# A change to a kernel

A Trainium2 kernel in raw Bass for eight cores. Each change is traced through the code before it is run; then its result is given, and at the end why.

## The inputs

From the reference program:

~~~python
D_MODEL = 1024
BATCH = 8
SEQ = 2048
DEPTH = 4
DEC_BATCH = 128
DEC_SEQ = 4
PAST_LEN = 16384
PAGE_SIZE = 128
N_AB = (DEPTH + 1) // 2
N_C = DEPTH // 2
D_POOL = D_MODEL // 2
POOL_WINDOWS = (2, 4, 8, 16)
N_POOL_GROUPS = len(POOL_WINDOWS)
POOL_GROUP = D_POOL // N_POOL_GROUPS
POOL_HIST = max(POOL_WINDOWS) - 1
D_GMLP = D_MODEL // 2
GMLP_CHUNK = 128
H_GMLP = 4
GMLP_HEAD = D_GMLP // H_GMLP
D_IN_AB = D_POOL + 2 * D_GMLP
D_MIX_AB = D_POOL + D_GMLP
D_CONV = D_MODEL
CONV_WIDTH = 31
CONV_HIST = CONV_WIDTH - 1
D_FF = 4 * D_MODEL
EPS = 1e-6
kernel_name = 'pool_gmlp_conformer_hybrid_step'
def setup_inputs(seed: int = 0) -> dict:
    key = jax.random.key(seed)
    ks = jax.random.split(key, 24)
    f32 = jnp.float32
    def nrm(k, shape, s):
        return s * jax.random.normal(k, shape, f32)
    return {
        'x_prompt': nrm(ks[0], (BATCH, SEQ, D_MODEL), 1.0),
        'x_sample': nrm(ks[1], (DEC_BATCH, DEC_SEQ, D_MODEL), 1.0),
        'state_pool': nrm(ks[2], (N_AB, DEC_BATCH, POOL_HIST, D_POOL), 1.0),
        'state_conv': nrm(ks[3], (N_C, DEC_BATCH, CONV_HIST, D_CONV), 0.5),
        'norm_mix': 1.0 + nrm(ks[4], (DEPTH, D_MODEL), 0.02),
        'norm_ffn': 1.0 + nrm(ks[5], (DEPTH, D_MODEL), 0.02),
        'norm_final': 1.0 + nrm(ks[6], (D_MODEL,), 0.02),
        'ab_w_in': nrm(ks[7], (N_AB, D_MODEL, D_IN_AB), D_MODEL ** -0.5),
        'ab_pool_w': nrm(ks[8], (N_AB, N_POOL_GROUPS, POOL_GROUP, POOL_GROUP), POOL_GROUP ** -0.5),
        'ab_pool_scale': 1.0 + nrm(ks[9], (N_AB, D_POOL), 0.02),
        'ab_ln_g': 1.0 + nrm(ks[10], (N_AB, D_GMLP), 0.02),
        'ab_ln_b': nrm(ks[11], (N_AB, D_GMLP), 0.02),
        'ab_ws': nrm(ks[12], (N_AB, H_GMLP, GMLP_CHUNK, GMLP_CHUNK), GMLP_CHUNK ** -0.5),
        'ab_bs': 1.0 + nrm(ks[13], (N_AB, H_GMLP, GMLP_CHUNK), 0.02),
        'ab_w_out': nrm(ks[14], (N_AB, D_MIX_AB, D_MODEL), D_MIX_AB ** -0.5),
        'c_w_pw1': nrm(ks[15], (N_C, D_MODEL, 2 * D_CONV), D_MODEL ** -0.5),
        'c_w_dw': nrm(ks[16], (N_C, CONV_WIDTH, D_CONV), CONV_WIDTH ** -0.5),
        'c_b_dw': nrm(ks[17], (N_C, D_CONV), 0.02),
        'c_ln_g': 1.0 + nrm(ks[18], (N_C, D_CONV), 0.02),
        'c_ln_b': nrm(ks[19], (N_C, D_CONV), 0.02),
        'c_w_pw2': nrm(ks[20], (N_C, D_CONV, D_MODEL), D_CONV ** -0.5),
        'ffn_w1': nrm(ks[21], (DEPTH, D_MODEL, D_FF), D_MODEL ** -0.5),
        'ffn_w2': nrm(ks[22], (DEPTH, D_FF, D_MODEL), D_FF ** -0.5),
    }
~~~

## The kernel

This version passes the check below. Parts that the changes do not touch are left out, as marked.

~~~python
import numpy as np
import concourse.bass as bass
import concourse.mybir as mybir
from concourse.bass_utils import run_bass_kernel_spmd
F32 = mybir.dt.float32
BF16 = mybir.dt.bfloat16
U8 = mybir.dt.uint8
AF = mybir.ActivationFunctionType
ALU = mybir.AluOpType
NCORES = 8
D = 1024
SEQ = 2048
NS = 64
NSEQ = 16
NTOK = SEQ + NS
# ... lines 16 to 19 left out
NB = 64
# ... lines 21 to 41 left out
    def up(self, key, by=1):
        self.n += by
        self.points[key] = self.n
        return self.sem, by
    def at(self, key):
        return self.sem, self.points.get(key, 0) if self.points.get("counting") else self.points[key]
# ... lines 48 to 51 left out
    def wait_ge(self, sem, val):
        if val > self.seen.get(sem.name, 0):
            self.seen[sem.name] = val
            self.e.wait_ge(sem, val)
# ... lines 56 to 64 left out
        before = self.freed.get(b)
# ... lines 66 to 71 left out
TILES = [Tile(512 * t, 512) for t in range(4)] + [Tile(SEQ, NS)]
def write_program(tables):
# ... lines 74 to 78 left out
    xT = din("xT", [D, NTOK])
    spT = din("spT", [2, 512, NSEQ, 15])
    sp_tm = din("sp_tm", [2, NSEQ, 15, 512])
    scP = din("scP", [2, 128, NB, 4, NSEQ])
    wP_d = din("wP", [2, 128, NB, ND * 8])
# ... lines 84 to 98 left out
    w_pw2_d = din("c_w_pw2", [2, D, D])
    w1_d = din("ffn_w1", [DEPTH, D, 4 * D])
    w2_d = din("ffn_w2", [DEPTH, 4 * D, D])
    yT = dout("yT", [D, NTOK])
    npp = dout("npp", [2, 512, 15])
    nps_old = dout("nps_old", [2, NSEQ, 11, 512])
    nps_new = dout("nps_new", [2, 512, NS])
    ncp = dout("ncp", [2, 128, 8, 32])
    ncs_old = dout("ncs_old", [2, NSEQ, 26, D])
    ncs_new = dout("ncs_new", [2, 128, 8, NS])
    gv = dout("gv", [2, NS, 512])
    PE, ACT, DVE, POOL, SP = (Engine(e) for e in (nc.tensor, nc.scalar, nc.vector, nc.gpsimd, nc.sync))
    def signal(name):
        return Signal(nc, name, tables.setdefault(name, {"counting": True}))
    d_const, d_blk = signal("d_const"), signal("d_blk")
    d_x = [signal("d_x%d" % i) for i in range(6)]
# ... lines 115 to 121 stand in the diff
    d_y = signal("d_y")
    ssum = signal("ssum")
    hacc, oacc = signal("hacc"), signal("oacc")
    vacc, aacc, uacc, macc, gacc, pacc, rsum = (signal(n) for n in ("vacc", "aacc", "uacc", "macc", "gacc", "pacc", "rsum"))
    sacc, cacc, conv, lsum, csum = (signal(n) for n in ("sacc", "cacc", "conv", "lsum", "csum"))
    squared, logged, rooted = signal("squared"), signal("logged"), signal("rooted")
    relued, vgelu, acopied, ugelu, vlog, vroot, pmixed = (
        signal(n) for n in ("relued", "vgelu", "acopied", "ugelu", "vlog", "vroot", "pmixed"))
    sigm, stgs, convw, convsq, meansq, silued, clog, croot = (
        signal(n) for n in ("sigm", "stgs", "convw", "convsq", "meansq", "silued", "clog", "croot"))
    warmed = signal("warmed")
    ready, added, normed, hid, xnew = (signal(n) for n in ("ready", "added", "normed", "hid", "xnew"))
    vstat, vnorm, pooledr, gpart, gated = (signal(n) for n in ("vstat", "vnorm", "pooledr", "gpart", "gated"))
    glu, built, cvcopy, cstat, cnorm, csamp = (signal(n) for n in ("glu", "built", "cvcopy", "cstat", "cnorm", "csamp"))
    halo, summed, zeroed = signal("halo"), signal("summed"), signal("zeroed")
    def sb(name, shape, dt=F32):
        return nc.alloc_sbuf_tensor(name, list(shape), dt)
    X = sb("X", [128, 8, NTOK])
    A = sb("A", [128, 8 * NTOK], BF16)
    Av = A[:].rearrange("p (c t) -> p c t", t=NTOK)
# ... lines 142 to 144 left out
    mean_b = sb("mean_b", [128, 128], BF16)
    blk8 = sb("blk8_sb", [128, 16, 8], BF16)
    eps_t, warm = sb("eps_t", [128, 1]), sb("warm", [128, 1])
    n_rt, s_rt = sb("n_rt", [128, 512]), sb("s_rt", [128, NS])
    WORKB = 40960
    work = sb("work", [128, WORKB], U8)
    psum = nc.alloc_psum_tensor("psum", [128, 8, 512], F32)
    banks = Banks()
# ... lines 153 to 183 left out
    pw2 = wview(0, [8, D], BF16)
    gluP = A[:, 0:NB * GC].rearrange("p (b s) -> p b s", s=GC)
    gsP = wview(16384, [NB, ND, NSEQ], BF16)
    gl, hs_s = wview(26624, [8, NS], F32), wview(28672, [8, NS], BF16)
    stg_s = wview(29696, [8, 4, NSEQ], BF16)
    sgs = [wview(30720 + 2048 * j, [512], F32) for j in range(2)]
    csv = wview(26624, [NB, NSEQ], F32)
# ... lines 191 to 196 left out
    Ds, rs_s = wview(20480, [8, NS], F32), wview(24576, [NS], F32)
    cvb_s, sqb_s = wview(22528, [8, NS], BF16), wview(23552, [8, NS], BF16)
# ... lines 199 to 207 left out
    PSS = 3
    def ps_mean(t):
        return 4 + 2 * (t % 2)
    def ps_sq(t):
        return 5 + 2 * (t % 2)
# ... lines 213 to 215 left out
    def late_norm(l):
        return AB_NORMS[l][4][0] if l % 2 == 0 else ("f", l, 1)
# ... lines 218 to 240 left out
    def norm_dst(key):
# ... lines 242 to 244 left out
        return Av[:, :, t.x0:t.x0 + t.n]
# ... lines 246 to 249 left out
    def x_ready(key, half=1):
        kind, l, t = key
        if kind == "f":
            return xnew.at(("p", l, t, 7))
        if kind == "y":
            return xnew.at(last_x(DEPTH, t))
        if l == 0:
            return d_x[half if t == 0 else t + 1].at("x")
        return xnew.at(last_x(l, t))
    def oct_(ap):
        return ap.rearrange("p (s q) -> p q s", q=8)
    def by8(ap):
        return ap.rearrange("p (q s) -> p q s", q=8)
    def smp(ap):
# ... lines 264 to 269 stand in the diff
    def last_x(l, t):
        return ("o", l - 1, 3, t, 7)
    def sp_program():
        xv = xT.rearrange("(c p) t -> p c t", p=128)
        for h in range(2):
            SP.e.dma_start(out=X[:, 4 * h:4 * h + 4, 0:512], in_=xv[:, 4 * h:4 * h + 4, 0:512]).then_inc(*d_x[h].up("x", 16))
        SP.e.dma_start(out=pcols[:], in_=pcols_d).then_inc(*d_const.up("pcols", 16))
# ... lines 277 to 300 left out
        for l in (1, 3):
            SP.wait_ge(*d_gl.at((l, "p")))
        SP.wait_ge(*d_old.at(3))
    def sp_ab_params(l):
        i = l // 2
        if l > 0:
            SP.wait_ge(*csum.at(("p", l - 1, 4, 7)))
        for dst, src in ((Cst, bs_d[i].partition_broadcast(128)), (maskT, maskT_d), (bdmask, bdmask_d),
                         (invcnt, invcnt_d)):
            SP.e.dma_start(out=dst, in_=src).then_inc(*d_abp.up(l, 16))
    def sp_ab(l):
        i = l // 2
        SP.e.dma_start(out=nps_old[i], in_=sp_tm[i, :, 4:15, :]).then_inc(*d_old.up(l, 16))
        SP.wait_ge(*vnorm.at((l, 3, 3)))
        SP.e.dma_start(out=lng_bc, in_=lng_d[i].partition_broadcast(128)).then_inc(*d_lnbc.up(l, 16))
        SP.e.dma_start(out=lnb_bc, in_=lnb_d[i].partition_broadcast(128)).then_inc(*d_lnbc.up(l, 16))
        SP.wait_ge(*acopied.at((l, 3, 3)))
        with nc.allow_non_contiguous_dma(reason="small rows of state and history"):
# ... lines 319 to 327 left out
        SP.e.dma_start(out=nps_new[i].rearrange("(c p) t -> p c t", p=128), in_=a_cmp).then_inc(*d_st.up((l, "s"), 16))
        SP.wait_ge(*vnorm.at((l, 4, "gv")))
        SP.e.dma_start(out=gv[i], in_=vf[:NS, 0, :]).then_inc(*d_gv.up(l, 16))
    def sp_c(l):
        i = l // 2
        SP.e.dma_start(out=ncs_old[i], in_=sc_tm[i, :, 4:30, :]).then_inc(*d_old.up(l, 16))
        SP.wait_ge(*glu.at((l, 4, 7)))
        SP.e.dma_start(out=ncs_new[i], in_=gl).then_inc(*d_gl.up((l, "s"), 16))
        SP.wait_ge(*stgs.at(l))
        SP.wait_ge(*zeroed.at((l, "new")))
        with nc.allow_non_contiguous_dma(reason="16 new columns"):
            for q in range(4):
                for ii in range(8):
                    SP.e.dma_start(out=gsP[q:128:8, ii:NB:8, 4, :],
# ... lines 342 to 350 stand in the diff
                SP.wait_ge(*cacc.at((l, 3, 7)))
            if blk == 32:
                for cc in range(8):
                    SP.wait_ge(*d_sh[cc][0].at((l, NSH - 1)))
# ... lines 355 to 360 stand in the diff
                for ii in range(8):
                    SP.e.dma_start(out=Ds[16 * ii:16 * ii + 16, :, 16 * r:16 * r + 16], in_=csv[r:128:8, ii:NB:8, :]
                                   ).then_inc(*d_sos.up(l, 16))
    def load(page, j, key, dst, src):
        POOL.e.dma_start(out=dst, in_=src).then_inc(*d_w[page][j].up(key, 16))
    def load_w1(l, q):
        p, wv = w1_page(l, q), w1_d[l].rearrange("(kc p) n -> p kc n", p=128)
# ... lines 368 to 373 left out
    def load_va(l, j):
        wv = w_in_d[l // 2].rearrange("(kc p) n -> p kc n", p=128)
        lo = 1024 if j == 0 else 0
        load(VA, j, (l, "va"), rview(VA, 4096 * j, 8, 512), wv[:, :, lo:lo + 512])
    def load_u(l):
        wv = w_in_d[l // 2].rearrange("(kc p) n -> p kc n", p=128)
        load(U, 0, (l, "u"), rview(U, 0, 8, 512), wv[:, :, 512:1024])
        load(U, 1, (l, "u"), rview(U, 4096, 4, 128), pool_w_d[l // 2].rearrange("g c d -> c g d"))
    def load_out(l):
        load(OUT, 0, (l, "out"), rview(OUT, 0, 8, D), w_out_d[l // 2].rearrange("(kc p) n -> p kc n", p=128))
    def load_pw1(l, j):
        load(PW1[j], 0, (l, "pw1"), rview(PW1[j], 0, 8, D),
             w_pw1_d[l // 2].rearrange("(kc p) n -> p kc n", p=128)[:, :, j * D:(j + 1) * D])
    def pool_program():
# ... lines 388 to 394 left out
        POOL.e.dma_start(out=blk8[:], in_=blk8_d.rearrange("p (c r) -> p c r", r=8)).then_inc(*d_blk.up("blk", 16))
        for l in range(DEPTH):
# ... lines 397 to 405 left out
            else:
                POOL.wait_ge(*silued.at((l, 3, 3)))
                load_w1(l, 0)
                POOL.wait_ge(*silued.at((l, 3, 5)))
                load_w2(l, 0)
                POOL.wait_ge(*silued.at((l, 3, 7)))
# ... lines 412 to 436 left out
    def pool_ws(l):
        i = l // 2
        if l > 0:
            POOL.wait_ge(*csum.at(("p", l - 1, 4, 7)))
        POOL.e.dma_start(out=wmT, in_=wsT_d[i].rearrange("h s t -> s h t")).then_inc(*d_ws.up(l, 16))
        POOL.e.dma_start(out=wmTs, in_=wsTs_d[i].rearrange("h s t -> s h t")).then_inc(*d_ws.up(l, 16))
    def pool_ab(l):
        if l > 0:
            POOL.wait_ge(*csum.at(("p", l - 1, 4, 7)))
        POOL.e.memset(a_ext[:, :, 0:15], 0.0).then_inc(*halo.up((l, 0)))
        for T in range(5):
# ... lines 448 to 451 left out
            for g in range(4):
# ... lines 453 to 464 left out
                for step in range(g + 1):
# ... lines 466 to 472 left out
                    POOL.e.tensor_tensor(out=sl(dst, lo, L), in0=sl(cur, lo, L), in1=sl(cur, lo - sh, L - sh), op=ALU.add
# ... lines 474 to 478 left out
    def shuffle_in(eng, j, l, c, i0, i1):
        eng.wait_ge(*glu.at((l, 3, c)))
# ... lines 481 to 484 left out
        POOL.e.dma_start(out=wPs[c % 2], in_=wP_d[l // 2, :, 8 * c:8 * c + 8, :]).then_inc(*d_wP[c % 2].up((l, c), 16))
    def pool_c(l):
# ... lines 487 to 489 left out
        POOL.wait_ge(*d_gv.at(l - 1))
        POOL.e.memset(gsP[:, :, 4, :], 0.0).then_inc(*zeroed.up((l, "new")))
        POOL.e.memset(gluP[:, :, 0:HALO], 0.0).then_inc(*zeroed.up((l, "halo")))
# ... lines 493 to 508 stand in the diff
        pe_norm(("a", 0, 0))
        for l in range(DEPTH):
            (pe_ab if l % 2 == 0 else pe_c)(l)
            pe_ffn(l)
    def pe_take(key, sig, point, b=None):
        b, before = banks.take(key, (sig, point), b)
        if before:
            PE.wait_ge(*before[0].at(before[1]))
        return b
    def pe_norm(key):
        n = TILES[key[2]].n
        b = pe_take(("n",) + key, logged, key)
        PE.wait_ge(*added.at(key))
        PE.e.matmul(psum[:, b, :n], lhsT=ones_b[:], rhs=norm_dst(key)[:, 0, :], start=True, stop=True).then_inc(*ssum.up(key))
    def mm8(out, lhs, rhs):
        for k in range(8):
            ins = PE.e.matmul(out, lhsT=lhs(k), rhs=rhs(k), start=(k == 0), stop=(k == 7), skip_group_check=True)
        return ins
    def pe_project(acc, key, w, ti):
        t = TILES[ti]
        for o in range(8):
            if ti < 4 or o == 0:
                b = pe_take(key + (o if ti < 4 else 7,), xnew, key + (o if ti < 4 else 7,))
            cols = psum[:, b, :] if ti < 4 else smp(psum[:, b, :])[:, o, :]
            ins = mm8(cols, lambda k: w[:, k, o * 128:(o + 1) * 128], lambda k: Av[:, k, t.x0:t.x0 + t.n])
            if ti < 4 or o == 7:
                ins.then_inc(*acc.up(key + (o,)))
    def pe_ffn(l):
        def hidden(q, ti):
            t, p, key = TILES[ti], w1_page(l, q), ffn_norm(l, q, ti)
            w1 = rview(p, 0, 8, 1024)
# ... lines 540 to 545 stand in the diff
                if ti < 4 or j == 0:
                    b = pe_take(("h", l, q, ti, j if ti < 4 else 7), hid, (l, q, ti, j if ti < 4 else 7))
                if j % 4 == 0:
                    PE.wait_ge(*d_w[p][j // 4].at((l, "w1", q)))
                    PE.wait_ge(*normed.at(("f", l, ti, 7)))
                cols = psum[:, b, :] if ti < 4 else smp(psum[:, b, :])[:, j, :]
                ins = mm8(cols, lambda k: w1[:, k, j * 128:(j + 1) * 128], lambda k: Av[:, k, t.x0:t.x0 + t.n])
                if ti < 4 or j == 7:
                    ins.then_inc(*hacc.up((l, q, ti, j)))
        def outer(q, ti, key=None):
# ... lines 556 to 560 left out
            for o in range(8):
                if key and o == 5:
                    pe_norm(key)
                point = ("o", l, q, ti, o if ti < 4 else 7)
                if ti < 4 or o == 0:
                    b = pe_take(point, xnew, point)
                cols = psum[:, b, :] if ti < 4 else smp(psum[:, b, :])[:, o, :]
                ins = mm8(cols, lambda k: w2[:, k, o * 128:(o + 1) * 128], lambda k: hb[:, k, :t.n])
                if ti < 4 or o == 7:
                    ins.then_inc(*oacc.up(point))
# ... lines 571 to 580 left out
        if l == DEPTH - 1:
            pe_norm(("y", l, 3))
            pe_norm(("y", l, 4))
    def pe_ab_gate(l, T):
        PE.wait_ge(*vnorm.at((l, T, 3 if T < 4 else "z")))
        for hd in range(4):
            if T < 4:
                b = pe_take(("g", l, T, hd), gpart, (l, T, hd))
                for k2 in range(4):
                    ins = PE.e.matmul(psum[:, b, 128 * k2:128 * k2 + 128], lhsT=zb[:, k2, hd * 128:(hd + 1) * 128],
                                      rhs=wmT[:, hd, :], start=(k2 == 0), stop=(k2 == 3), skip_group_check=True)
                ins.then_inc(*gacc.up((l, T, hd)))
# ... lines 593 to 595 left out
            ins = PE.e.matmul(smp(psum[:, b, :])[:, hd, :], lhsT=zb[:NS, 0, hd * 128:(hd + 1) * 128], rhs=wmTs[:, hd, :],
                              start=(hd == 0), stop=(hd == 3), skip_group_check=True)
            if hd == 3:
                ins.then_inc(*gacc.up((l, 4, 3)))
    def pe_ab_mix(l, T):
        t, pw = TILES[T], rview(U, 4096, 4, 128)
        PE.wait_ge(*d_w[U][1].at((l, "u")))
        for g in range(4):
# ... lines 604 to 606 left out
            ins = PE.e.matmul(psum[:, b, :] if T < 4 else smp(psum[:, b, :])[:, g, :], lhsT=pw[:, g, :],
                              rhs=Av[:, g, t.x0:t.x0 + t.n], start=True, stop=True, skip_group_check=True)
            ins.then_inc(*macc.up((l, T, g)))
    def pe_ab(l):
        w_v, w_a, w_u = rview(VA, 0, 8, 512), rview(VA, 4096, 8, 512), rview(U, 0, 8, 512)
        def four(acc, name, freed, T, w, mix=False):
            t = TILES[T]
            for c in range(4):
                if mix and c == 2 and T < 4:
                    pe_ab_mix(l, T - 1)
                if T < 4:
                    b = pe_take((name, l, T, c), freed, (l, T, c))
                elif c == 0:
                    b = pe_take((name, l, 4, 3), freed, (l, "cmp") if freed is acopied else (l, 4, 3))
                cols = psum[:, b, :] if T < 4 else smp(psum[:, b, :])[:, c, :]
                ins = mm8(cols, lambda k: w[:, k, c * 128:(c + 1) * 128], lambda k: Av[:, k, t.x0:t.x0 + t.n])
                if T < 4 or c == 3:
                    ins.then_inc(*acc.up((l, T, c)))
            if mix and T == 4:
                pe_ab_mix(l, 3)
        def proj(ti, key=None):
# ... lines 628 to 659 left out
    def pe_c(l):
        w_c, w_s = rview(PW1[0], 0, 8, D), rview(PW1[1], 0, 8, D)
        for ti in MIXT:
            t, h = TILES[ti], norm_dst(("c", l, ti))
            for c in range(8):
                if ti in C_NORM and c == 5:
                    pe_norm(("c", l, C_NORM[ti]))
                if ti < 4:
                    b1 = pe_take(("c", l, ti, c), glu, (l, ti, c) if ti < 3 else (l, "new", c))
                    b2 = pe_take(("s", l, ti, c), sigm, (l, ti, c))
                elif c == 0:
                    b1 = pe_take(("c", l, 4, 7), glu, (l, 4, 7))
                    b2 = pe_take(("s", l, 4, 7), sigm, (l, 4, 7))
# ... lines 673 to 677 left out
                ins = mm8(o2, lambda k: w_s[:, k, c * 128:(c + 1) * 128], lambda k: h[:, k, :])
                if ti < 4 or c == 7:
                    ins.then_inc(*sacc.up((l, ti, c)))
                ins = mm8(o1, lambda k: w_c[:, k, c * 128:(c + 1) * 128], lambda k: h[:, k, :])
                if ti < 4 or c == 7:
                    ins.then_inc(*cacc.up((l, ti, c)))
        def sums(c, pair):
            for t in pair:
                if c == 0:
                    pe_take(("lm", l, t), cnorm, (l, t, 3, "mean"), ps_mean(t))
                    pe_take(("lq", l, t), cstat, (l, t), ps_sq(t))
                PE.wait_ge(*cvcopy.at((l, t, c)))
                PE.e.matmul(psum[:, ps_mean(t), :], lhsT=mean_b[:], rhs=cvb[t % 2], start=(c == 0), stop=(c == 7),
                            skip_group_check=True)
                PE.wait_ge(*convsq.at((l, t, c)))
                PE.e.matmul(psum[:, ps_sq(t), :], lhsT=mean_b[:], rhs=sqb[t % 2], start=(c == 0), stop=(c == 7),
                            skip_group_check=True).then_inc(*lsum.up((l, t, c)))
        PE.wait_ge(*zeroed.at((l, "halo")))
        PE.wait_ge(*d_hc.at(l))
        PE.wait_ge(*d_shs.at(l))
        for blk in range(NB):
            c = blk // 8
            if blk % 8 == 0:
                PE.wait_ge(*d_sh[c][0].at((l, NSH - 1)))
# ... lines 702 to 719 stand in the diff
        def group(t, o, b=None):
            b = pe_take(("p", l, t, o), xnew, ("p", l, t, o), b)
# ... lines 722 to 755 stand in the diff
        act_squares(("a", 0, 0), 1)
        act_root(("a", 0, 0))
        for l in range(DEPTH):
            (act_ab if l % 2 == 0 else act_c)(l)
            act_ffn(l)
    def act_squares(key, half):
        t = TILES[key[2]]
        lo, hi = (4 * half, 4 * half + 4) if t.n == 512 else (0, 8)
        if half and t.n < 512:
            return
        ACT.wait_ge(*x_ready(key, half))
# ... lines 767 to 770 left out
    def act_log(key):
# ... lines 772 to 775 left out
        ACT.e.activation(out=norm_rt(key)[:, :n], in_=psum[:, banks.of[("n",) + key], :n], func=AF.Ln, scale=1.0 / D,
# ... lines 777 to 783 left out
    def act_ffn(l):
        evictions = [(q, ti, j) for q in range(4) for ti in range(5) for j in (range(8) if ti < 4 else [7])]
        for n, (q, ti, j) in enumerate(evictions):
# ... lines 787 to 789 left out
                ACT.wait_ge(*gated.at((l, 3, 3)))
            if n >= 2:
                ACT.wait_ge(*hid.at((l,) + evictions[n - 2]))
            ACT.e.activation(out=rbs[n % 2], in_=psum[:, banks.of["h", l, q, ti, j], :], func=AF.Relu
# ... lines 794 to 800 stand in the diff
                    act_squares(key, 0)
                if j == 1 or ti == 4:
                    act_squares(key, 1)
                if j == 7:
# ... lines 805 to 811 left out
    def act_ab_mix(l, T):
        t = TILES[T]
        for g in range(4):
            ACT.wait_ge(*macc.at((l, T, g)))
            ps = psum[:, banks.of["m", l, T, g], :] if T < 4 else smp(psum[:, banks.of["m", l, 4, 3], :])[:, g, :]
            ACT.e.activation(out=Av[:, g, t.x0:t.x0 + t.n], in_=ps, func=AF.Identity, scale=pc(PC_PSCALE + l // 2 * 4 + g)
                             ).then_inc(*pmixed.up((l, T, g)))
    def act_ab(l):
        ACT.wait_ge(*d_const.at("pcols"))
        def gelu_u(T):
            for c in range(4) if T < 4 else [3]:
# ... lines 823 to 827 left out
                if T < 4:
                    out, ps = u[:, c, :], psum[:, banks.of["u", l, T, c], :]
                else:
                    out, ps = u_s, smp(psum[:, banks.of["u", l, 4, 3], :])[:, 0:4, :]
                ACT.e.activation(out=out, in_=ps, func=AF.Gelu).then_inc(*ugelu.up((l, T, c)))
        for T in range(5):
# ... lines 834 to 839 left out
            for k2 in range(ns):
# ... lines 841 to 843 left out
                ACT.e.activation(out=vf[:m, k2, :], in_=psum[:m, banks.of["v", l, T, k2], :], func=AF.Gelu
# ... lines 845 to 879 left out
    def act_c(l):
        i = l // 2
        n = 0
        for ti in MIXT:
            for c in range(8) if ti < 4 else [7]:
                if ti in C_NORM:
                    key = "c", l, C_NORM[ti]
                    if c == 0:
                        if ti in (1, 2):
                            ACT.wait_ge(*cacc.at((l, ti - 1, 7)))
# ... lines 890 to 892 left out
                if n >= 2:
                    ACT.wait_ge(*glu.at(gates[n - 2]))
                ps, sg = psum[:, banks.of["s", l, ti, c], :], sgs[n % 2]
                ACT.e.activation(out=by8(sg) if ti < 4 else sg, in_=oct_(ps) if ti < 4 else ps, func=AF.Sigmoid
                                 ).then_inc(*sigm.up((l, ti, c)))
                gates = (gates if n else []) + [(l, ti, c) if ti < 3 or ti == 4 else (l, "new", c)]
# ... lines 899 to 901 left out
            if ti == 4:
                ACT.wait_ge(*glu.at((l, 4, 7)))
                ACT.e.activation(out=stg_s, in_=gl.rearrange("p c (s q) -> p c q s", q=4), func=AF.Copy
                                 ).then_inc(*stgs.up(l))
        def squares(c, pair):
            for t in pair:
                if c or t >= 2:
                    ACT.wait_ge(*lsum.at((l, t, c - 1) if c else (l, t - 2, 7)))
                ACT.e.activation(out=by8(sqb[t % 2]), in_=cv(c, t), func=AF.Square).then_inc(*convsq.up((l, t, c)))
        for blk in range(NB):
            ACT.wait_ge(*conv.at((l, blk | 1)))
            if blk >= NEV:
                ACT.wait_ge(*d_ev[blk % NEV].at((l, blk - NEV)))
            else:
# ... lines 916 to 926 stand in the diff
                ACT.wait_ge(*cnorm.at((l, t - 2, 3)))
            ACT.e.activation(out=rs[t % 2], in_=psum[:, ps_mean(t), :], func=AF.Square).then_inc(*meansq.up((l, t)))
        def roots(tiles):
            for t in tiles:
                ACT.wait_ge(*cstat.at((l, t)))
                ACT.e.activation(out=rs[t % 2], in_=rs[t % 2], func=AF.Ln, bias=eps_t[:, 0:1]).then_inc(*clog.up((l, t)))
            for t in tiles:
                ACT.wait_ge(*clog.at((l, t)))
                ACT.e.activation(out=rs[t % 2], in_=rs[t % 2], func=AF.Exp, scale=-0.5).then_inc(*croot.up((l, t)))
        def silu(t, c):
            ACT.wait_ge(*cnorm.at((l, t, c // 2)))
            ACT.e.activation(out=by8(Av[:, c, 512 * t:512 * t + 512]), in_=cv(c, t), func=AF.Silu,
                             scale=pc(PC_CLG + 8 * i + c), bias=pc(PC_CLB + 8 * i + c)).then_inc(*silued.up((l, t, c)))
        def preload(func, key):
            if len(key) > 1:
                ACT.wait_ge(*warmed.at(key[1]))
# ... lines 943 to 957 stand in the diff
        for c in range(8):
            silu(2, c)
        ACT.wait_ge(*d_sos.at(l))
        ACT.e.activation(out=sqb_s, in_=Ds, func=AF.Square).then_inc(*convsq.up((l, "s")))
        act_squares(("f", l, 0), 0)
        act_squares(("f", l, 0), 1)
        for c in range(8):
            silu(3, c)
        ACT.wait_ge(*lsum.at((l, "s")))
        b = banks.of["ls", l]
        ACT.e.activation(out=rs_s, in_=psum[:, b, 0:NS], func=AF.Square).then_inc(*meansq.up((l, "s")))
        ACT.wait_ge(*cstat.at((l, "s", "var")))
        ACT.e.activation(out=rs_s, in_=rs_s, func=AF.Ln, bias=eps_t[:, 0:1]).then_inc(*clog.up((l, "s")))
        act_log(("f", l, 0))
        ACT.wait_ge(*clog.at((l, "s")))
        ACT.e.activation(out=rs_s, in_=rs_s, func=AF.Exp, scale=-0.5).then_inc(*croot.up((l, "s")))
# ... lines 974 to 980 stand in the diff
    def dve_program():
        DVE.e.memset(ones_b[:], 1.0).then_inc(*ready.up("ones"))
        DVE.e.memset(mean_b[:], 1.0 / D).then_inc(*ready.up("mean"))
        DVE.e.memset(eps_t[:], EPS).then_inc(*ready.up("eps"))
        dve_add_chunks(("a", 0, 0))
        DVE.wait_ge(*d_const.at("pcols"))
        for c in range(8):
            dve_apply(("a", 0, 0), c)
# ... lines 989 to 995 left out
        DVE.e.tensor_tensor(out=wmT, in0=wmT, in1=maskT.unsqueeze(1).to_broadcast([128, 4, 128]), op=ALU.mult
                            ).then_inc(*ready.up(("wmT", l)))
        DVE.e.tensor_tensor(out=wmTs, in0=wmTs, in1=bdmask.unsqueeze(1).to_broadcast([64, 4, 64]), op=ALU.mult
                            ).then_inc(*ready.up(("ws", l)))
    def dve_add_chunks(key):
        sq = norm_dst(key)
        DVE.wait_ge(*squared.at(key + (8,)))
        for w in (4, 2, 1):
            if w < 4:
                DVE.wait_ge(*added.at(key + (2 * w,)))
            DVE.e.tensor_tensor(out=sq[:, 0:w, :], in0=sq[:, 0:w, :], in1=sq[:, w:2 * w, :], op=ALU.add
                                ).then_inc(*added.up(key + (w,) if w > 1 else key))
    def dve_apply(key, c):
        t = TILES[key[2]]
        out, x, r = norm_dst(key)[:, c, :], X[:, c, t.x0:t.x0 + t.n], norm_rt(key)
        if key[0] == "y":
            out = x
        DVE.wait_ge(*rooted.at(key))
        DVE.e.scalar_tensor_tensor(out=out, in0=x, scalar=pc(norm_gain(key) + c), in1=r, op0=ALU.mult, op1=ALU.mult
                                   ).then_inc(*normed.up(key + (c,)))
    def dve_add(sig, key, ti):
        t, o = TILES[ti], key[-1]
        DVE.wait_ge(*sig.at(key))
        ps = psum[:, banks.of[key], :]
# ... lines 1020 to 1023 left out
        if sig is csum:
# ... lines 1025 to 1027 left out
        DVE.e.tensor_tensor(out=x, in0=ps, in1=x, op=ALU.add).then_inc(*xnew.up(key))
    def dve_ffn(l):
        def outer(q, ti, key=None):
            if q == 0:
                DVE.wait_ge(*xnew.at(("p", l, ti, 7)))
            else:
                DVE.wait_ge(*xnew.at(("o", l, q - 1, ti, 7)))
            for o in range(8) if ti < 4 else [7]:
                if key:
                    dve_apply(key, o)
                dve_add(oacc, ("o", l, q, ti, o), ti)
        n = 0
        for q in range(4):
            for ti in range(5):
                t, key = TILES[ti], ffn_norm(l, q, ti)
                hb = hids[(5 * q + ti) % 2]
                for j in range(8) if ti < 4 else [7]:
                    DVE.wait_ge(*relued.at((l, q, ti, j)))
                    if q or ti > 1:
                        m = 5 * q + ti - 2
                        DVE.wait_ge(*oacc.at(("o", l, m // 5, m % 5, 7)))
                    DVE.e.tensor_tensor(out=hb[:, j, :] if ti < 4 else hb[:, :, :NS],
                                        in0=psum[:, banks.of["h", l, q, ti, j], :] if ti < 4 else smp(psum[:, banks.of["h", l, q, ti, j], :]),
# ... lines 1051 to 1057 stand in the diff
                        dve_add_chunks(key)
                if key and ti == 4:
                    dve_add_chunks(key)
                if q == 0 and ti == 0 and l % 2 == 0:
# ... lines 1062 to 1064 left out
                if key and ti == 4:
                    for c in range(8):
                        dve_apply(key, c)
# ... lines 1068 to 1070 left out
        if l == DEPTH - 1:
            for t in (3, 4):
                dve_add_chunks(("y", l, t))
            for t in (3, 4):
                for c in range(8):
                    dve_apply(("y", l, t), c)
    def dve_ab_gate(l, T):
        i, t = l // 2, TILES[T]
        for hd in range(4):
            DVE.wait_ge(*gacc.at((l, T, hd if T < 4 else 3)))
            DVE.wait_ge(*ready.at(("cst", l)))
            if T < 4:
                ps, cst, out = psum[:, banks.of["g", l, T, hd], :].rearrange("p (k t) -> p k t", t=128), Cst[:, hd, :], tmp
                cst, out = cst.unsqueeze(1).to_broadcast([128, 4, 128]), tmp.rearrange("p (k t) -> p k t", t=128)
                to, uu = tmp, u[:, hd, :]
            else:
                ps = smp(psum[:, banks.of["g", l, 4, 3], :])[:, hd, :].rearrange("p (s j) -> p s j", j=4)
# ... lines 1088 to 1093 left out
            DVE.e.scalar_tensor_tensor(out=out, in0=ps, scalar=pc(PC_GLG + 4 * i + hd), in1=cst, op0=ALU.mult, op1=ALU.add
# ... lines 1095 to 1098 left out
            DVE.e.tensor_tensor(out=Av[:, 4 + hd, t.x0:t.x0 + t.n], in0=to, in1=uu, op=ALU.mult
# ... lines 1100 to 1123 left out
    def dve_ab(l):
        i = l // 2
        for T in range(5):
# ... lines 1127 to 1145 left out
            if T == 4:
# ... lines 1147 to 1150 left out
                DVE.e.scalar_tensor_tensor(out=vf[:m, 0, :], in0=vf[:m, 0, :], scalar=vr[:m, 0:1], in1=lnb_bc[:m, :],
                                           op0=ALU.mult, op1=ALU.add).then_inc(*vnorm.up((l, 4, "gv")))
                dve_add_chunks(keys[0])
            if T and l:
                DVE.wait_ge(*xnew.at(last_x(l, T - 1)))
# ... lines 1156 to 1162 left out
            if T == 0:
                DVE.wait_ge(*rsum.at(l))
                DVE.wait_ge(*d_abp.at(l))
                for hd in range(4):
                    DVE.e.scalar_tensor_tensor(out=Cst[:, hd, :], in0=psum[:, banks.of["rs", l], 128 * hd:128 * hd + 128],
                                               scalar=pc(PC_GLB + 4 * i + hd), in1=Cst[:, hd, :], op0=ALU.mult, op1=ALU.add
# ... lines 1169 to 1171 left out
    def dve_c(l):
# ... lines 1173 to 1175 left out
        for ti in MIXT:
            for c in range(8) if ti < 4 else [7]:
                key = ("c", l, C_NORM[ti]) if ti in C_NORM else None
                if key and c == 3:
                    dve_add_chunks(key)
                if key and c >= 6:
                    for k in range(4 * c - 24, 4 * c - 20):
                        dve_apply(key, k)
                DVE.wait_ge(*sigm.at((l, ti, c)))
                DVE.wait_ge(*cacc.at((l, ti, c)))
                ps, sg = psum[:, banks.of["c", l, ti, c], :], sgs[n % 2]
                n += 1
                if ti == 4:
                    DVE.e.tensor_tensor(out=gl, in0=smp(ps), in1=smp(sg), op=ALU.mult).then_inc(*glu.up((l, 4, c)))
                    continue
                DVE.e.tensor_tensor(out=stage[:, c, :, 64 * ti:64 * ti + 64], in0=oct_(ps), in1=by8(sg), op=ALU.mult
                                    ).then_inc(*glu.up((l, ti, c)))
                if ti == 3:
                    if c == 0:
                        DVE.wait_ge(*d_gl.at((l, "s")))
                        DVE.wait_ge(*stgs.at(l))
                    DVE.e.tensor_tensor(out=by8(gl[:, c, 0:32]), in0=oct_(ps)[:, :, 60:64], in1=by8(sg)[:, :, 60:64],
                                        op=ALU.mult).then_inc(*glu.up((l, "new", c)))
# ... lines 1199 to 1207 left out
        def copies(c, pair):
            for t in pair:
                if c or t >= 2:
                    DVE.wait_ge(*lsum.at((l, t, c - 1) if c else (l, t - 2, 7)))
# ... lines 1212 to 1221 stand in the diff
        DVE.wait_ge(*d_blk.at("blk"))
# ... lines 1223 to 1237 stand in the diff
            DVE.e.tensor_tensor(out=rs[t % 2], in0=psum[:, ps_sq(t), :], in1=rs[t % 2], op=ALU.subtract
                                ).then_inc(*cstat.up((l, t)))
        def two(g, t):
            return Dv[:, 2 * g:2 * g + 2, :, 64 * t:64 * t + 64]
        def minus_mean(t, g):
            DVE.e.tensor_tensor(out=two(g, t), in0=two(g, t),
                                in1=by8(psum[:, ps_mean(t), :]).unsqueeze(1).to_broadcast([128, 2, 8, 64]), op=ALU.subtract
                                ).then_inc(*cnorm.up((l, t, g, "mean")))
        def times_root(t, g):
            DVE.wait_ge(*croot.at((l, t)))
            DVE.wait_ge(*cnorm.at((l, t, g, "mean")))
            DVE.e.tensor_tensor(out=two(g, t), in0=two(g, t),
                                in1=by8(rs[t % 2]).unsqueeze(1).to_broadcast([128, 2, 8, 64]), op=ALU.mult
                                ).then_inc(*cnorm.up((l, t, g)))
# ... lines 1252 to 1290 stand in the diff
        DVE.wait_ge(*lsum.at((l, "s")))
        DVE.e.tensor_tensor(out=rs_s, in0=psum[:, b, NS:2 * NS], in1=rs_s, op=ALU.subtract
                            ).then_inc(*cstat.up((l, "s", "var")))
        DVE.e.tensor_tensor(out=Ds, in0=Ds, in1=psum[:, b, 0:NS].unsqueeze(1).to_broadcast([128, 8, NS]), op=ALU.subtract
                            ).then_inc(*cstat.up((l, "s", "sub")))
        DVE.wait_ge(*croot.at((l, "s")))
# ... lines 1297 to 1306 stand in the diff
    dve_program()
    pool_program()
    sp_program()
# ... lines 1310 to 1331 left out
def kernel(x_prompt, x_sample, state_pool, state_conv, norm_mix, norm_ffn, norm_final,
# ... lines 1333 to 1337 left out
    bdw = np.repeat(f(c_b_dw).reshape(2, NB, 16).transpose(2, 0, 1).reshape(16, 2 * NB), 8, axis=0)
# ... lines 1339 to 1342 left out
    wP = np.zeros((2, 16, 8, NB, ND, 8), np.float32)
    for q in range(8):
        for d in range(ND):
            for r in range(8):
                k = 30 - 8 * d - r + q
                if 0 <= k < CW:
                    wP[:, :, q, :, d, r] = w[:, k].reshape(2, NB, 16).transpose(0, 2, 1)
# ... lines 1350 to 1379 left out
    R = res.results
# ... lines 1381 to 1383 left out
    ncp = np.stack([R[c]["ncp"].reshape(2, 128, 8, 8, 4).transpose(0, 4, 3, 2, 1).reshape(2, 32, D)[:, 2:]
# ... lines 1385 to 1400 left out
~~~

## The check

Each version is built for the chip and then run in the instruction-level simulator with its race detector on. The run must end, and the outputs must be finite and agree with the reference within bounds. A version can fail by a data race, a semaphore race, a deadlock, NaN or inf, wrong values, a read of memory that it has not written, or a refusal by the build. The simulator fills memory that was never written with NaN and refuses most reads of bytes that still belong to an earlier tile.

## Change 1, to the kernel above

~~~diff
--- before.py
+++ after.py
@@ -115,7 +115,8 @@
     d_abp, d_ws, d_hist, d_st, d_gv, d_old = (signal(n) for n in ("d_abp", "d_ws", "d_hist", "d_st", "d_gv", "d_old"))
     d_lnbc = signal("d_lnbc")
     d_w = [[signal("d_w%d_%d" % (s, j)) for j in range(2)] for s in range(4)]
-    d_hc, d_shs, d_gl, d_pw2, d_sos = (signal(n) for n in ("d_hc", "d_shs", "d_gl", "d_pw2", "d_sos"))
+    d_hc, d_shs, d_gl, d_sos = (signal(n) for n in ("d_hc", "d_shs", "d_gl", "d_sos"))
+    d_pw2 = [signal("d_pw2_%d" % j) for j in range(3)]
     d_wP = [signal("d_wP%d" % j) for j in range(2)]
     d_sh = [[signal("d_sh%d_%d" % (c, j)) for j in range(2)] for c in range(8)]
     d_ev = [signal("d_ev%d" % j) for j in range(NEV)]
@@ -264,6 +265,8 @@
         return ap.rearrange("p (c t) -> p c t", t=NS)
     def cv(c, t):
         return Dv[:, c, :, 64 * t:64 * t + 64]
+    def pw2_part(k):
+        return (0, 0, 0, 0, 1, 1, 2, 2)[k]
     def conv_landed(eng, l, blk):
         for j in range(NEV):
             eng.wait_ge(*d_ev[j].at((l, max(b for b in range(blk + 1) if b % NEV == j))))
@@ -342,9 +345,6 @@
                                    in_=stg_s[16 * ii:16 * ii + 16, :, q, :]).then_inc(*d_shs.up(l, 16))
         for c in range(8):
             shuffle_in(SP, 0, l, c, 0, NSH)
-        SP.wait_ge(*glu.at((l, "new", 7)))
-        with nc.allow_non_contiguous_dma(reason="small state rows"):
-            SP.e.dma_start(out=ncp[i], in_=gl[:, :, 0:32]).then_inc(*d_gl.up((l, "p"), 16))
         for blk in range(NB):
             c, ii = blk // 8, blk % 8
             if blk == 0:
@@ -355,6 +355,9 @@
                     SP.wait_ge(*d_sh[cc][1].at((l, 7)))
             SP.wait_ge(*convw.at((l, blk)))
             SP.e.dma_start(out=Dv[16 * ii:16 * ii + 16, c, :, :], in_=evs[blk % NEV]).then_inc(*d_ev[blk % NEV].up((l, blk), 16))
+        SP.wait_ge(*glu.at((l, "new", 7)))
+        with nc.allow_non_contiguous_dma(reason="small state rows"):
+            SP.e.dma_start(out=ncp[i], in_=gl[:, :, 0:32]).then_inc(*d_gl.up((l, "p"), 16))
         SP.wait_ge(*csamp.at((l, "in", 1)))
         with nc.allow_non_contiguous_dma(reason="16 columns of the sample"):
             for r in range(4):
@@ -493,16 +496,18 @@
         POOL.e.dma_start(out=gsP[:, :, 0:4, :], in_=scP[i]).then_inc(*d_hc.up(l, 16))
         load_wP(l, 0)
         load_wP(l, 1)
+        pw2_v = w_pw2_d[i].rearrange("(kc p) n -> p kc n", p=128)
+        POOL.wait_ge(*cacc.at((l, 2, 7)))
+        POOL.e.dma_start(out=pw2[:, 0:4, :], in_=pw2_v[:, 0:4, :]).then_inc(*d_pw2[0].up(l, 16))
         for c in range(8):
             shuffle_in(POOL, 1, l, c, NSH, 8)
-        POOL.wait_ge(*cacc.at((l, 3, 7)))
-        pw2_v = w_pw2_d[i].rearrange("(kc p) n -> p kc n", p=128)
-        POOL.e.dma_start(out=pw2[:, 0:6, :], in_=pw2_v[:, 0:6, :]).then_inc(*d_pw2.up((l, 0), 16))
         for c in range(2, 8):
             POOL.wait_ge(*built.at((l, 8 * c - 9)))
             load_wP(l, c)
+        conv_landed(POOL, l, NB - 9)
+        POOL.e.dma_start(out=pw2[:, 4:6, :], in_=pw2_v[:, 4:6, :]).then_inc(*d_pw2[1].up(l, 16))
         conv_landed(POOL, l, NB - 1)
-        POOL.e.dma_start(out=pw2[:, 6:8, :], in_=pw2_v[:, 6:8, :]).then_inc(*d_pw2.up((l, 1), 16))
+        POOL.e.dma_start(out=pw2[:, 6:8, :], in_=pw2_v[:, 6:8, :]).then_inc(*d_pw2[2].up(l, 16))
     def pe_program():
         PE.wait_ge(*ready.at("ones"))
         PE.wait_ge(*ready.at("mean"))
@@ -540,6 +545,8 @@
             for j in range(8):
                 if key and ti < 4 and j == 7:
                     pe_norm(key)
+                if l % 2 and q == 0 and ti == 0 and j == 1:
+                    pe_norm(late_norm(l))
                 if l % 2 == 0 and q == 0 and ti == 0 and j == 4:
                     pe_ab_gate(l, 4)
                     pe_ab_mix(l, 4)
@@ -702,18 +709,18 @@
                 PE.wait_ge(*d_sh[c][1].at((l, 7)))
             if blk % 2 == 0:
                 b = pe_take(("cv", l, blk // 2), convw, (l, blk + 1), blk // 2 % 3)
-            if blk % 32 == 0:
-                pe_take(("cs", l, blk // 32), csamp, (l, "in", blk // 32), PSS)
             PE.wait_ge(*built.at((l, blk)))
             dg = dgs[blk % 3]
             for d in range(ND):
                 PE.e.matmul(psum[:, b, 256 * (blk % 2):256 * (blk % 2) + 256], lhsT=dg[:, d, :],
                             rhs=gluP[:, blk, HALO - d:GC - d], start=(d == 0), stop=(d == ND - 1), skip_group_check=True)
+            if blk % 32 == 0:
+                pe_take(("cs", l, blk // 32), csamp, (l, "in", blk // 32), PSS)
             for d in range(ND):
                 ins = PE.e.matmul(psum[:, PSS, 16 * (blk % 32):16 * (blk % 32) + 16], lhsT=dg[:, d, :],
                                   rhs=gsP[:, blk, 4 - d, :], start=(d == 0), stop=(d == ND - 1), skip_group_check=True)
             ins.then_inc(*conv.up((l, blk)))
-            if blk % 8 == 1 and c > 1:
+            if blk % 8 == 5 and c > 1:
                 sums(c - 2, (0, 1))
         sums(6, (0, 1))
         sums(7, (0, 1))
@@ -722,34 +729,48 @@
             for k in range(8):
                 if o == 0:
                     PE.wait_ge(*silued.at((l, t, k)))
-                    PE.wait_ge(*d_pw2.at((l, k // 6)))
                 ins = PE.e.matmul(psum[:, b, :], lhsT=pw2[:, k, o * 128:(o + 1) * 128],
                                   rhs=Av[:, k, 512 * t:512 * t + 512], start=(k == 0), stop=(k == 7), skip_group_check=True)
             ins.then_inc(*csum.up(("p", l, t, o)))
-        for o in range(8):
+        def four(t, bs):
+            for o in range(4):
+                pe_take(("p", l, t, o), xnew, ("p", l, t, o), bs[o])
+            for k in range(8):
+                PE.wait_ge(*silued.at((l, t, k)))
+                if t == 0:
+                    PE.wait_ge(*d_pw2[pw2_part(k)].at(l))
+                for o in range(4):
+                    ins = PE.e.matmul(psum[:, bs[o], :], lhsT=pw2[:, k, o * 128:(o + 1) * 128],
+                                      rhs=Av[:, k, 512 * t:512 * t + 512], start=(k == 0), stop=(k == 7), skip_group_check=True)
+                    if k == 7:
+                        ins.then_inc(*csum.up(("p", l, t, o)))
+        four(0, (0, 1, 2, ps_sq(0)))
+        for o in range(4, 8):
             group(0, o, o % 4)
-            sums(o, (2, 3))
+            if o > 4:
+                sums(o - 5, (2, 3))
         for o in range(8):
             group(1, o, o % 4)
-        banks.n = 0
-        for o in range(8):
-            if o == 4:
-                b = pe_take(("ls", l), cstat, (l, "s", "sub"))
-                PE.wait_ge(*cvcopy.at((l, "s")))
-                PE.wait_ge(*convsq.at((l, "s")))
-                for x, src in ((0, cvb_s), (1, sqb_s)):
-                    for c in range(8):
-                        ins = PE.e.matmul(psum[:, b, NS * x:NS * x + NS], lhsT=mean_b[:], rhs=src[:, c, :], start=(c == 0),
-                                          stop=(c == 7), skip_group_check=True)
-                ins.then_inc(*lsum.up((l, "s")))
-            if o == 7:
-                pe_norm(("f", l, 0))
-            group(2, o)
-        for o in range(8):
+            if o < 5:
+                sums(o + 3, (2, 3))
+        four(2, (0, 1, 2, 3))
+        for o in range(4, 8):
+            group(2, o, o)
+        four(3, (0, 1, 2, 3))
+        banks.n = 4
+        b = pe_take(("ls", l), cstat, (l, "s", "sub"))
+        PE.wait_ge(*cvcopy.at((l, "s")))
+        PE.wait_ge(*convsq.at((l, "s")))
+        for x, src in ((0, cvb_s), (1, sqb_s)):
+            for c in range(8):
+                ins = PE.e.matmul(psum[:, b, NS * x:NS * x + NS], lhsT=mean_b[:], rhs=src[:, c, :], start=(c == 0),
+                                  stop=(c == 7), skip_group_check=True)
+        ins.then_inc(*lsum.up((l, "s")))
+        pe_norm(("f", l, 0))
+        for o in range(4, 8):
             group(3, o)
         PE.wait_ge(*silued.at((l, 4, 7)))
         pe_project(csum, ("p", l, 4), pw2, 4)
-        pe_norm(("f", l, 1))
     def act_program():
         ACT.wait_ge(*ready.at("eps"))
         act_squares(("a", 0, 0), 0)
@@ -794,7 +815,7 @@
                              ).then_inc(*relued.up((l, q, ti, j)))
             if q == 0 and ti == 0 and j == 5 and l % 2 == 0:
                 act_ab_mix(l, 4)
-            if q == 0 and ti == 0 and j == 0:
+            if q == 0 and ti == 0 and j == l % 2:
                 act_root(late_norm(l))
             if key:
                 if j == 0 or ti == 4:
@@ -916,11 +937,12 @@
                 ACT.wait_ge(*glu.at((l, "new", 7)))
             ACT.e.activation(out=evs[blk % NEV], in_=psum[:, banks.of["cv", l, blk // 2], 256 * (blk % 2):256 * (blk % 2) + 256],
                              func=AF.Identity, bias=pc(PC_BDW + i * NB + blk)).then_inc(*convw.up((l, blk)))
-            if blk % 8 == 7 and blk > 8:
-                conv_landed(ACT, l, blk // 8 * 8 - 1)
-                squares(blk // 8 - 1, (0, 1))
-        conv_landed(ACT, l, NB - 1)
-        squares(7, (0, 1))
+            if blk % 8 == 1 and blk > 16:
+                conv_landed(ACT, l, blk // 8 * 8 - 9)
+                squares(blk // 8 - 2, (0, 1))
+        for c in (6, 7):
+            conv_landed(ACT, l, 8 * c + 7)
+            squares(c, (0, 1))
         def mean_square(t):
             ACT.wait_ge(*lsum.at((l, t, 7)))
             if t >= 2:
@@ -943,15 +965,17 @@
             ACT.e.activation(out=warm[:], in_=eps_t[:], func=func).then_inc(*warmed.up(key[0]))
         preload(AF.Ln, [(l, "ln")] + ([(l - 2, "silu")] if l > 1 else []))
         mean_square(0)
-        roots((0,))
         mean_square(1)
-        roots((1,))
+        roots((0, 1))
         preload(AF.Silu, [(l, "silu"), (l, "ln")])
         for c in range(8):
             silu(0, c)
         for c in range(8):
+            if c < 6 and c % 2 == 0:
+                squares(c // 2, (2, 3))
+            silu(1, c)
+        for c in range(3, 8):
             squares(c, (2, 3))
-            silu(1, c)
         mean_square(2)
         mean_square(3)
         roots((2, 3))
@@ -974,7 +998,7 @@
         act_exp(("f", l, 0))
         for c in range(8):
             ACT.wait_ge(*cnorm.at((l, "s")))
-            ACT.e.activation(out=Av[:, c, SEQ:NTOK], in_=Ds[:, c, :], func=AF.Silu,
+            ACT.e.activation(out=Av[:, c, SEQ:NTOK], in_=Ds[:, (c + 4) % 8, :], func=AF.Silu,
                              scale=pc(PC_CLG + 8 * i + c), bias=pc(PC_CLB + 8 * i + c)).then_inc(*silued.up((l, 4, c)))
         act_squares(("f", l, 1), 0)
         act_squares(("f", l, 1), 1)
@@ -1051,7 +1075,8 @@
                                         in1=rbs[n % 2] if ti < 4 else smp(rbs[n % 2]), op=ALU.mult).then_inc(*hid.up((l, q, ti, j)))
                     n += 1
                     if q == 0 and ti == 0:
-                        dve_apply(late_norm(l), j)
+                        for c in [j] if l % 2 == 0 else [[], [], [0], [1, 2], [3], [4, 5], [6], [7]][j]:
+                            dve_apply(late_norm(l), c)
                         if j == 5 and l % 2 == 0:
                             dve_ab_gate(l, 4)
                     if key and j == 4:
@@ -1212,10 +1237,11 @@
                 DVE.e.tensor_copy(by8(cvb[t % 2]), cv(c, t)).then_inc(*cvcopy.up((l, t, c)))
         def sample_in(half):
             DVE.wait_ge(*conv.at((l, 32 * half + 31)))
-            DVE.wait_ge(*d_gl.at((l, "p")))
+            if half:
+                DVE.wait_ge(*d_gl.at((l, "p")))
             DVE.wait_ge(*d_shs.at(l))
             b = pcols[:, PC_BDW + i * NB + 32 * half:PC_BDW + i * NB + 32 * half + 32]
-            DVE.e.tensor_tensor(out=csv[:, 32 * half:32 * half + 32, :],
+            DVE.e.tensor_tensor(out=csv[:, 32 - 32 * half:64 - 32 * half, :],
                                 in0=psum[:, PSS, :].rearrange("p (b s) -> p b s", s=NSEQ),
                                 in1=b.unsqueeze(2).to_broadcast([128, 32, NSEQ]), op=ALU.add
                                 ).then_inc(*csamp.up((l, "in", half)))
@@ -1223,15 +1249,16 @@
         build(0)
         build(1)
         for blk in range(NB):
+            if blk == 32:
+                sample_in(0)
             if blk + 2 < NB:
                 build(blk + 2)
-            if blk == 32:
-                sample_in(0)
-            if blk % 8 == 7 and blk > 8:
-                conv_landed(DVE, l, blk // 8 * 8 - 1)
-                copies(blk // 8 - 1, (0, 1))
-        conv_landed(DVE, l, NB - 1)
-        copies(7, (0, 1))
+            if blk % 8 == 1 and blk > 16:
+                conv_landed(DVE, l, blk // 8 * 8 - 9)
+                copies(blk // 8 - 2, (0, 1))
+        for c in (6, 7):
+            conv_landed(DVE, l, 8 * c + 7)
+            copies(c, (0, 1))
         def variance(t):
             DVE.wait_ge(*meansq.at((l, t)))
             DVE.wait_ge(*lsum.at((l, t, 7)))
@@ -1252,39 +1279,43 @@
         def add(t, o):
             dve_add(csum, ("p", l, t, o), t)
         variance(0)
-        minus_mean(0, 0)
-        minus_mean(0, 1)
-        times_root(0, 0)
-        minus_mean(0, 2)
-        times_root(0, 1)
-        minus_mean(0, 3)
-        times_root(0, 2)
-        times_root(0, 3)
         variance(1)
+        for g in range(4):
+            minus_mean(0, g)
+        for g in range(4):
+            times_root(0, g)
+        for g in range(4):
+            minus_mean(1, g)
+            if g % 2:
+                add(0, g - 1)
+                add(0, g)
         sample_in(1)
         for g in range(4):
-            minus_mean(1, g)
-        for g in range(4):
             times_root(1, g)
-        for o in range(8):
-            copies(o, (2, 3))
-            add(0, o)
+            if g < 3:
+                copies(g, (2, 3))
+            add(0, g + 4)
+        for o in range(5):
+            copies(o + 3, (2, 3))
+            add(1, o)
         variance(2)
         variance(3)
         for g in range(4):
             minus_mean(2, g)
-            add(1, g)
+            if g < 3:
+                add(1, g + 5)
         for g in range(4):
             times_root(2, g)
-            add(1, g + 4)
         DVE.wait_ge(*d_sos.at(l))
         DVE.e.tensor_copy(cvb_s, Ds).then_inc(*cvcopy.up((l, "s")))
         for g in range(4):
             minus_mean(3, g)
+        for o in range(4):
+            add(2, o)
         for g in range(4):
             times_root(3, g)
         dve_add_chunks(("f", l, 0))
-        for o in range(8):
+        for o in range(4, 8):
             add(2, o)
         b = banks.of["ls", l]
         DVE.wait_ge(*meansq.at((l, "s")))
@@ -1297,10 +1328,13 @@
         DVE.wait_ge(*cstat.at((l, "s", "sub")))
         DVE.e.tensor_tensor(out=Ds, in0=Ds, in1=rs_s.unsqueeze(1).to_broadcast([128, 8, NS]), op=ALU.mult
                             ).then_inc(*cnorm.up((l, "s")))
-        dve_add_chunks(("f", l, 1))
+        add(3, 0)
+        add(3, 1)
         for o in range(8):
             dve_apply(("f", l, 0), o)
+        for o in range(2, 8):
             add(3, o)
+        dve_add_chunks(("f", l, 1))
         add(4, 7)
     pe_program()
     act_program()
~~~

### Trace

1. Hunks in order.
- `d_pw2` becomes three signals; `pw2_part` maps k to one of them.
- The SP store of `ncp` from `gl` moves behind the 64 eviction DMAs.
- POOL loads pw2 as 0:4 (after `cacc` of tile 2), 4:6 (after block 55 lands), 6:8 (after block 63).
- For odd layers `pe_norm(late_norm(l))` moves into the FFN at j==1; the ACT root goes to j==l%2, and the DVE applies follow a list.
- `sums`, `squares` and `copies` for pair (0,1) move later. The `cs` take moves after the conv matmuls.
- The PE tail gains `four` with banks 0,1,2,5 and 0..3; `banks.n` becomes 4.
- ACT and DVE tails are reordered. The csv halves are swapped, and the sample Silu reads `Ds[:, (c + 4) % 8, :]`.

2. csv swap. `csv[:, 32 - 32 * half:64 - 32 * half, :]` puts block b at (b+32)%64. SP copies `csv[r:128:8, ii:NB:8, :]`, so position ii+8c' goes to Ds chunk c'. Block ii+8c lands in chunk (c+4)%8. Does any reader still use the old place? The mean and square matmuls sum all eight chunks, so order is immaterial. Subtract and multiply broadcast over chunks. Silu reads (c+4)%8 with the gain and bias of c. The bias slice still uses 32*half, the true block. The values agree.

3. csv bytes. csv is 26624..30720; gl is 26624..28672; hs_s 28672..29696; stg_s 29696..30720. Half 0 now covers hs_s and stg_s. `d_shs.at(l)` shows that the DMAs reading stg_s landed, and conv 31 follows PE's matmuls on hs_s, which complete in program order. Half 1 covers gl and waits for `d_gl.at((l, "p"))`. The delayed `ncp` store therefore still reads intact gl. gsP ends at 26624, so it does not touch it. SP reaches that store after its loop, which needs only convw; DVE reaches `sample_in(1)` later and nothing in SP's loop needs it. No cycle.

4. pw2 loads. Rows are 2048 B: 0:4 is 0..8192, 4:6 is 8192..12288, 6:8 up to 16384. Who owns 0..8192 when tile 2 ends? The old load of 0:6 waited for tile 3, so a normalised tile probably lives there. `if ti in (1, 2): ACT.wait_ge(*cacc.at((l, ti - 1, 7)))` shows two buffers by tile parity: tile 2 reuses tile 0's. The line giving their offsets is left out. If even tiles have the lower 8192 bytes, `cacc` of (l,2,7), tile 2's last matmul, frees them. The other two loads wait later than the old ones did, 4:6 through block 55. Nothing printed contradicts this.
PE: k 0..3 waits signal 0, 4..5 signal 1, 6..7 signal 2, all in `four(0, ...)`, ahead of every other pw2 read. Each signal carries one DMA per layer.

5. Conv loop. ACT and DVE at blk 17 call `conv_landed(..., 7)` and handle channel 0; at blk 57 they wait for 47 and handle channel 5; afterwards 55 and 63 for 6 and 7. Could block 7 leave an empty max? The old first call, at blk 15, also used 7. PE runs sums(0) at blk 21 and sums(5) at 61. Blk 21 needs build(21), made at DVE blk 19, and the copy from blk 17. DVE blk 25 needs lsum 0, which needs builds only to 21. ACT blk 25 likewise. At 32, `sample_in(0)` waits for conv 31, whose build exists; PE's conv 32 uses build 32, also made, then takes bank 3 on csamp before its first write. No cycle.

6. First tail part. DVE does variance 0 and 1 before any minus_mean, so `roots((0, 1))` gets both cstats. minus_mean follows the meansq wait, so ACT and DVE do not read banks 4 or 6 together. `four(0, (0, 1, 2, ps_sq(0)))` takes 0,1,2 after convw and 5 after cstat 0. silued(0,·) needs times_root(0,·), which precedes DVE's add(0,0). Its four accumulation groups lie in four banks, so no start clears another's bits.
group(0,4) uses bank 0 after add(0,0). After group(0,5), sums(0) takes 4 (mean 0 done), 5 (add(0,3)), 6 and 7 (tile 1). add(0,3) precedes copies(0), so bank 5 is free. group(0,7) takes bank 3 after csamp 1, already issued by then.

7. Interlock with ACT. DVE copies(1) needs lsum(2,0): squares(0) comes right after silu(0,·), and copies(0) is done. squares(1) stands after silu(1,1), needing cnorm(1,0), done. squares(2) stands after silu(1,3), needing times_root(1,1), issued before copies(1). copies(2) needs lsum(2,1), hence squares(1), whose lsum(2,0) is available. times_root(1,3) comes before add(0,7), so silu(1,7) can run. Then squares 3..7, copies 3..7 and sums(3..7) after group(1,0..4): copies(7) needs sums(6) after group(1,3), whose bank 3 add(0,7) freed. group(1,4) needs bank 0, freed by add(1,0). The channels are 0..2 then 3..7, each once. rs reuse: mean_square(2) waits for cnorm(0,3).

8. Last tail part. `four(2)` takes 0..3 after add(1,4..7), all issued before add(2,0). group(2,4..7) takes 4..7, freed by minus_mean and variance of tiles 2 and 3, also earlier. `four(3)` needs add(2,0..3) and silu(3,·), whose times_root(3) follows those adds. With n=4 in the rotation, ls would take 4, f0 5, group(3,4..7) 6,7,0,1, the sample 2. These need add(2,4..7), add(3,0), add(3,1), add(3,2). DVE issues add(3,0) and add(3,1) before the f0 applies and add(3,2) before add(3,4). The body of `take` is left out, so this is the reading its calls suggest. ls needs cvcopy and convsq of the sample, both issued before. The two ls groups run one after the other. ACT squares ls first and DVE waits on meansq before reading that bank.

9. f1 norm. DVE's add_chunks(f1) waits for ACT's squares, which need xnew(1,7) only; it precedes add(4,7), which PE's sample projection does not await. In the FFN PE takes the norm bank at j==1, ACT roots after relu 1, and DVE applies channel 0 at j==2. ACT relu 2 waits for hid 0, done. The list [], [], [0], [1,2], [3], [4,5], [6], [7] covers all eight channels before tile 1. Even layers still use [j]. Does squaring f0 or f1 overwrite Av too early? x_ready is xnew of that tile's last group, after PE's reads. ACT's reuse of n_rt is guarded, if at all, in lines left out.

10. Forecast: no fault follows from the printed lines. The riskiest new access is the early pw2 write into bytes 0..8192; `POOL.wait_ge(*cacc.at((l, 2, 7)))` closes it if even tiles live there, as the parity suggests. The csv swap is closed by `(c + 4) % 8`. A pass is expected, a data race being the leading alternative.

Verdict before the run: it passes the check (chance of passing: 86 in 100).

### Result

The version passed the check. It also gave the right result on a Trainium2 chip.

## Why change 1 passed

A near version failed with a semaphore race:

~~~text
SemaphoreRace: PE (I-5498) waits for semaphore $126 d_pw2 >= 32, which can be met by Pool (I-25574) (incremented it to 32) and also by Pool (I-25582) (incremented it to 48): on hardware the wait may pass after either.
~~~

From that version to this one (the hunks that bear on the fault; 2 others are left out):

~~~diff
--- before.py
+++ after.py
@@ -116,5 +116,6 @@
     d_lnbc = signal("d_lnbc")
     d_w = [[signal("d_w%d_%d" % (s, j)) for j in range(2)] for s in range(4)]
-    d_hc, d_shs, d_gl, d_pw2, d_sos = (signal(n) for n in ("d_hc", "d_shs", "d_gl", "d_pw2", "d_sos"))
+    d_hc, d_shs, d_gl, d_sos = (signal(n) for n in ("d_hc", "d_shs", "d_gl", "d_sos"))
+    d_pw2 = [signal("d_pw2_%d" % j) for j in range(3)]
     d_wP = [signal("d_wP%d" % j) for j in range(2)]
     d_sh = [[signal("d_sh%d_%d" % (c, j)) for j in range(2)] for c in range(8)]
@@ -498,5 +499,5 @@
         pw2_v = w_pw2_d[i].rearrange("(kc p) n -> p kc n", p=128)
         POOL.wait_ge(*cacc.at((l, 2, 7)))
-        POOL.e.dma_start(out=pw2[:, 0:4, :], in_=pw2_v[:, 0:4, :]).then_inc(*d_pw2.up((l, 0), 16))
+        POOL.e.dma_start(out=pw2[:, 0:4, :], in_=pw2_v[:, 0:4, :]).then_inc(*d_pw2[0].up(l, 16))
         for c in range(8):
             shuffle_in(POOL, 1, l, c, NSH, 8)
@@ -505,7 +506,7 @@
             load_wP(l, c)
         conv_landed(POOL, l, NB - 9)
-        POOL.e.dma_start(out=pw2[:, 4:6, :], in_=pw2_v[:, 4:6, :]).then_inc(*d_pw2.up((l, 1), 16))
+        POOL.e.dma_start(out=pw2[:, 4:6, :], in_=pw2_v[:, 4:6, :]).then_inc(*d_pw2[1].up(l, 16))
         conv_landed(POOL, l, NB - 1)
-        POOL.e.dma_start(out=pw2[:, 6:8, :], in_=pw2_v[:, 6:8, :]).then_inc(*d_pw2.up((l, 2), 16))
+        POOL.e.dma_start(out=pw2[:, 6:8, :], in_=pw2_v[:, 6:8, :]).then_inc(*d_pw2[2].up(l, 16))
     def pe_program():
         PE.wait_ge(*ready.at("ones"))
@@ -738,5 +739,5 @@
                 PE.wait_ge(*silued.at((l, t, k)))
                 if t == 0:
-                    PE.wait_ge(*d_pw2.at((l, pw2_part(k))))
+                    PE.wait_ge(*d_pw2[pw2_part(k)].at(l))
                 for o in range(4):
                     ins = PE.e.matmul(psum[:, bs[o], :], lhsT=pw2[:, k, o * 128:(o + 1) * 128],
~~~

The place most easily broken is the three-part load of `pw2`. All three DMAs are issued from POOL, and the only wait between the second and the third is `conv_landed(POOL, l, NB - 1)`, which waits on `d_ev` and does not make the second part's completion precede the third's issue. A DMA's count is made of increments from engines that finish independently, so on one semaphore several DMAs in flight can fill each other's count; the Trainium skill's DMA page asks for one semaphore per in-flight buffer.

The near version used one `d_pw2` with points `(l, 0)`, `(l, 1)`, `(l, 2)`, which are 16, 32 and 48 for the first odd layer. Its message says PE's wait for 32 can be met by the increment to 32 and by the one to 48. The values 32 and 48 are the points of parts 1 and 2, so the two DMAs are the loads of `pw2[:, 4:6, :]` and `pw2[:, 6:8, :]`. PE could then read `pw2[:, 4:6, :]` before it landed.

In this version `d_pw2[pw2_part(k)].at(l)` waits on a semaphore that one DMA per layer raises, and `four(0, ...)` makes all three waits before any later `pw2` read. The kernel before the change also had two loads on one `d_pw2`; the printed lines do not show why that passed.

The near version also differs in two hunks that are not shown; its message names only `d_pw2`.

The trace in hindsight. The forecast was right. Step 4 holds the deciding fact, "Each signal carries one DMA per layer", but takes it as a count and never asks whether a shared signal would race, so the reason for the split went unstated; step 10 named the early write into bytes 0..8192 as riskiest instead. Two details were false, without effect on the forecast. Step 3 says that SP's loop needs only `convw`, but it also waits for `cacc` at block 0 and for `d_sh` at block 32; none of these needs `sample_in(1)`. Step 4 says that both other loads wait later than the old ones, but the load of 6:8 waits for `conv_landed(POOL, l, NB - 1)` as before; only 4:6 waits later. The owner of those bytes (step 4), the rotation after `banks.n = 4` (step 8) and the reuse of `n_rt` (step 9) rested on left-out lines or a guess; the pass, with a right result on the chip, shows that no fault came of them, not that each guess was right.

To carry over. When a load is split into several DMAs that may be in flight together, check that each part which a consumer waits for separately has its own semaphore, because an intermediate value of a shared one does not say which part landed.
